# A change to a kernel

A Trainium2 kernel in raw Bass. Each change is traced through the code before it is run; then its result is given, and at the end why.

## The inputs

From the reference program:

~~~python
D_MODEL = 1024
BATCH = 1
SEQ = 256
DEPTH = 1
CHUNK = 64
NORM_EPS = 1e-5
SB_HEADS = 8
SB_HEAD_DIM = 64
SB_WIDTH = SB_HEADS * SB_HEAD_DIM
Q_BLOCK = 128
POOL_WINDOWS = (2, 4, 8, 16)
POOL_GROUPS = len(POOL_WINDOWS)
POOL_GROUP_DIM = 128
POOL_WIDTH = POOL_GROUPS * POOL_GROUP_DIM
MIX_WIDTH = SB_WIDTH + POOL_WIDTH
IN_PROJ_WIDTH = 3 * SB_WIDTH + POOL_WIDTH
N_EXPERTS = 32
TOP_K = 4
D_FF = D_MODEL
SWIGLU_LIMIT = 7.0
SWIGLU_ALPHA = 1.702
EXPERT_BLOCK = 256
kernel_name = "stickbreak_pool_hybrid_moe"
_drawn_inputs = setup_inputs
def setup_inputs(seed: int = 0) -> dict:
    key = jax.random.key(seed)
    ks = jax.random.split(key, 17)
    f32 = jnp.float32
    nrm = lambda k, shape, s: jax.random.normal(k, shape, f32) * s
    L = DEPTH
    return {
        "x": jax.random.normal(ks[0], (BATCH, SEQ, D_MODEL), f32),
        "norm1_g": 1.0 + nrm(ks[1], (L, D_MODEL), 0.02),
        "w_in": nrm(ks[2], (L, D_MODEL, IN_PROJ_WIDTH), D_MODEL ** -0.5),
        "sb_norm_g": 1.0 + nrm(ks[3], (L, SB_WIDTH), 0.02),
        "w_pool": nrm(ks[4], (L, POOL_GROUPS, POOL_GROUP_DIM, POOL_GROUP_DIM), POOL_GROUP_DIM ** -0.5),
        "pool_scale": 1.0 + nrm(ks[5], (L, POOL_GROUPS, POOL_GROUP_DIM), 0.02),
        "w_out": nrm(ks[6], (L, MIX_WIDTH, D_MODEL), MIX_WIDTH ** -0.5),
        "norm2_g": 1.0 + nrm(ks[7], (L, D_MODEL), 0.02),
        "w_router": nrm(ks[8], (L, D_MODEL, N_EXPERTS), D_MODEL ** -0.5),
        "b_router": nrm(ks[9], (L, N_EXPERTS), 0.01),
        "w_gate_up": nrm(ks[10], (L, N_EXPERTS, D_MODEL, 2 * D_FF), D_MODEL ** -0.5),
        "b_gate_up": nrm(ks[11], (L, N_EXPERTS, 2 * D_FF), 0.02),
        "w_down": nrm(ks[12], (L, N_EXPERTS, D_FF, D_MODEL), D_FF ** -0.5),
        "b_down": nrm(ks[13], (L, N_EXPERTS, D_MODEL), 0.02),
        "final_norm_g": 1.0 + nrm(ks[14], (D_MODEL,), 0.02),
    }
def setup_inputs(seed=0):
    import zlib
    import numpy as np
    out = dict(_drawn_inputs(seed))
    spreads = {}
    factors = {'b_router': 2.869, 'b_gate_up': 6.653, 'b_down': 7.547, 'final_norm_g': 2.869}
    for name, (base, spread) in spreads.items():
        noise = np.random.default_rng([zlib.crc32(name.encode()), seed]).standard_normal(out[name].shape)
        drawn = base * np.exp(spread * noise) if base else spread * noise
        out[name] = __import__('jax').numpy.asarray(drawn.astype(out[name].dtype))
    for name, factor in factors.items():
        out[name] = (out[name] * factor).astype(out[name].dtype)
    return out
~~~

## The kernel

This version passes the check below. Parts that the changes do not touch are left out, as marked.

~~~python
from contextlib import ExitStack
import concourse.bass as bass
from concourse import mybir
F32 = mybir.dt.float32
I32 = mybir.dt.int32
BF16 = mybir.dt.bfloat16
ALU = mybir.AluOpType
ACT = mybir.ActivationFunctionType
AX_X = mybir.AxisListType.X
P = 128
EPS = 1e-5
TOP_K = 4
# ... lines 13 to 15 left out
SLOTS = 64
SENTINEL = 2.0e38
TAKEN = 3.0e38
def build(nc, x, norm1_g, w_in, sb_norm_g, w_pool, pool_scale, w_out, norm2_g, w_router, b_router,
          w_gate_up, b_gate_up, w_down, b_down, final_norm_g, out):
    _, S, D = x.shape
    NIN = w_in.shape[2]
    _, NE, _, F2 = w_gate_up.shape
    F = F2 // 2
    SBW = sb_norm_g.shape[1]
    _, NG, GC, _ = w_pool.shape
    HD = 64
    TT = S // P
    KD = D // P
    KF = F // P
    NPAIR = SBW // P
    HALF = 512
    assert (S, D, F, NIN, NE, SBW, NG, GC) == (256, 1024, 1024, 2048, 32, 512, 4, 128)
    CHUNK = 2048
    RING = 16
    UP_CHUNKS = KD
    DOWN_CHUNKS = KF // 2
    PER_EXPERT = UP_CHUNKS + DOWN_CHUNKS
    BODY = 4
    FIRST = 8
    NLOOP = (NE - FIRST) // BODY
# ... lines 42 to 67 stand in the diff
    LAST_SINGLE = 40
    rows = {
        "wgu": w_gate_up.rearrange("l e d f -> (l e d) f"),
        "wd": w_down.rearrange("l e f d -> (l e f) d"),
        "bgu": b_gate_up.rearrange("l e (r c) -> (l e) r c", c=HALF),
    }
    with ExitStack() as ctx:
        def sb(name, shape, dt=F32):
            return ctx.enter_context(nc.sbuf_tensor(name, shape, dt))
        def sem(name):
            return ctx.enter_context(nc.semaphore(name))
# ... lines 79 to 94 left out
        def part(lo, n, a=None):
            v = area[:, lo:lo + n]
            return v if a is None else v.rearrange("p (a b) -> p a b", a=a)
# ... lines 98 to 107 left out
        xT = part(0, 1024, KD)
# ... lines 109 to 112 left out
        wide = sb("wide", [P, D])
# ... lines 114 to 125 left out
        wrouter = sb("wrouter", [P, KD, NE])
# ... lines 127 to 129 left out
        vecs = sb("vecs", [16, P])
        vecT = sb("vecT", [P, 24])
        ident = sb("ident", [P, P])
        masks = sb("masks", [P, 4 * P])
        negtri, negones, before, headmean = [masks[:, P * i:P * (i + 1)] for i in range(4)]
# ... lines 135 to 137 left out
        ones = sb("ones", [P, P], BF16)
        before_b = sb("before_b", [P, P], BF16)
# ... lines 140 to 146 stand in the diff
        edge = sb("edge", [P, NG, 16])
        gate = sb("gate", [P, TT, NE])
# ... lines 149 to 153 left out
        acc = ctx.enter_context(nc.psum_tensor("acc", [P, TT, D], F32))
        bank = [acc[:, b // 2, (b % 2) * HALF:(b % 2 + 1) * HALF] for b in range(4)]
# ... lines 156 to 158 left out
        def d_step(src, k):
            lo = (k // 2) * 2 * P
            return src[:, lo + k % 2:lo + 2 * P:2]
        BG, BU, BY, BM = bank[4], bank[5], bank[6], bank[7]
        x_in = [sem(f"x_in{i}") for i in range(TT)]
        vecs_in = [sem(f"vecs_in{i}") for i in range(4)]
# ... lines 165 to 173 stand in the diff
        chunks_used = sem("chunks_used")
        gain_ok = sem("gain_ok")
        row_c, sel_ok = sem("row_c"), sem("sel_ok")
        out_done = sem("out_done")
        consts, ones_c, pool_c, iota_f, edge_c = map(sem, ("consts", "ones_c", "pool_c", "iota_f", "edge_c"))
        vec_t, vec_c, g1_c = sem("vec_t"), sem("vec_c"), sem("g1_c")
        warm = sem("warm")
        ssq, rtd, rinv, xn_ok = map(sem, ("ssq", "rtd", "rinv", "xn_ok"))
        tr, tr_c, tr_a, wrouter_c = map(sem, ("tr", "tr_c", "tr_a", "wrouter_c"))
        qk_ok, v_ok, u_ok, wo_half = map(sem, ("qk_ok", "v_ok", "u_ok", "wo_half"))
        q_c, k_c, v_c, v2_c, u_c = map(sem, ("q_c", "k_c", "v_c", "v2_c", "u_c"))
        win_add, win_out, mix_ok = map(sem, ("win_add", "win_out", "mix_ok"))
        z_ok, t1, t2, t3, l_add, l_ok, zc_ok, a_exp, a_ok, o_ok, o_c, sq_ok, ms_ok = map(
            sem, ("z_ok", "t1", "t2", "t3", "l_add", "l_ok", "zc_ok", "a_exp", "a_ok", "o_ok", "o_c",
                  "sq_ok", "ms_ok"))
        hs_rt, hs_inv, sbn = map(sem, ("hs_rt", "hs_inv", "sbn"))
        pool_ok, poolT_ok = sem("pool_ok"), sem("poolT_ok")
        wo_ok, x2_ok = sem("wo_ok"), sem("x2_ok")
        lp_ok, lp_c, g0_ok, x0_ok = map(sem, ("lp_ok", "lp_c", "g0_ok", "x0_ok"))
        lg_ok, lg_c, mx, ntop, t8, mr, mask_ok, ex_ok, exm_ok, den, gate_ok = map(
            sem, ("lg_ok", "lg_c", "mx", "ntop", "t8", "mr", "mask_ok", "ex_ok", "exm_ok", "den",
                  "gate_ok"))
        maskb_ok, rank_ok, rank_c, cnt_m, flag_ok, gtab_ok, gT_ok, gT_c, bd_ok = map(
            sem, ("maskb_ok", "rank_ok", "rank_c", "cnt_m", "flag_ok", "gtab_ok", "gT_ok", "gT_c",
                  "bd_ok"))
        pick_ok, info_ok, info_c, scat_ok, ga_ok, gb_ok, xa_ok, xb_ok = map(
            sem, ("pick_ok", "info_ok", "info_c", "scat_ok", "ga_ok", "gb_ok", "xa_ok", "xb_ok"))
        gc_ok, uc_ok, sig_ok, t_ok, h_ok, hT_ok, hT_c, y_lo, y_hi, comb_ok = map(
            sem, ("gc_ok", "uc_ok", "sig_ok", "t_ok", "h_ok", "hT_ok", "hT_c",
                  "y_lo", "y_hi", "comb_ok"))
        n_up, n_y, n_acc = map(sem, ("n_up", "n_y", "n_acc"))
        pre_ok, gain_c, y30, y31, *last_in = map(
# ... lines 206 to 211 stand in the diff
            if slot >= RING:
                return part((slot - RING + 1) * CHUNK, 2 * CHUNK)
            return ring[:, slot * CHUNK:(slot + 2) * CHUNK]
# ... lines 215 to 220 stand in the diff
            lo = s * D + half * HALF
            return place(slot)[:, lo:lo + HALF]
        OUT_PARTS = [(0, 0, 0, HALF), (0, 1, HALF, HALF), (1, 2, 0, HALF), (1, 3, HALF, 2 * P),
# ... lines 224 to 229 stand in the diff
            for tt in range(TT):
                sp.dma_start(xres[:, tt, :], x[0, tt * P:(tt + 1) * P, :]).then_inc(x_in[tt], 16)
            for k in range(KD):
                sp.dma_start(w_qk[:, k, :], w_in[0, k * P:(k + 1) * P, 0:2 * SBW]).then_inc(
                    wqk_in[k], 16)
            for w, col, done in ((w_v, 2 * SBW, wv_in), (w_u, 3 * SBW, wu_in)):
# ... lines 236 to 262 stand in the diff
                    sp.wait_ge(qk_ok, 1)
                elif s == 4:
                    sp.wait_ge(v_ok, 1)
                elif s == 6:
                    sp.wait_ge(u_ok, 2)
                elif s == RING:
                    sp.wait_ge(z_ok, NPAIR)
                    sp.wait_ge(o_ok, NPAIR)
                    sp.wait_ge(pool_ok, 2)
                elif s == RING + 2:
                    sp.wait_ge(ms_ok, NPAIR)
                elif s in (8, 10):
                    sp.wait_ge(wo_half, 1 + (s - 8) // 2)
                elif s == 11:
# ... lines 277 to 301 stand in the diff
                        sp.wait_ge(chunks_used, last_use(m0 + c) + 1)
# ... lines 303 to 311 stand in the diff
                for r in range(BODY):
                    load_expert(i * BODY + (FIRST + BODY + r), r * PER_EXPERT)
            base = NE - BODY
            for r in range(2):
                load_expert(base + r, r * PER_EXPERT)
            base *= PER_EXPERT
            for r, c, m in LAST_LOADS:
                if m is None:
                    load_two(base // PER_EXPERT + 2 + r, c, RING + c - 4)
                elif m < LAST_SINGLE:
                    sp.wait_ge(chunks_used, base + m + 2 - RING)
                    load_two(base // PER_EXPERT + 2 + r, c, slot_of(m))
                else:
                    for n in range(2):
                        sp.wait_ge(chunks_used, base + m + n + 1 - RING)
                        src = rows_of(NE - 1, c + n, 1)
                        dst = place(slot_of(m) + n).rearrange("p (s f) -> p s f", s=src.shape[1])
                        sp.dma_start(dst, src).then_inc(
                            last_in[(m - LAST_SINGLE) // 2] if n else chunk_in[slot_of(m) // 2], 16)
            sp.wait_ge(fin, 1)
            sp.dma_start(out[0, 0:P, :], xn[:, 0, :]).then_inc(out_done, 16)
            sp.wait_ge(fin, 2)
            sp.dma_start(out[0, P:2 * P, HALF:D], xn[:, 1, HALF:D]).then_inc(out_done, 16)
            sp.wait_ge(out_done, 48)
        @block.gpsimd
        def _(pool):
            g = nc.gpsimd
            g.memset(ident[:], 0.0).then_inc(pool_c, 1)
# ... lines 340 to 361 left out
            for gr in range(NG):
                pool.wait_ge(u_c, gr // 2 + 1)
                src = uT[:, gr, :]
                for lev in range(gr + 1):
# ... lines 366 to 370 left out
                    dst = win[lev % 2]
# ... lines 372 to 374 left out
                    src = dst
        @block.scalar
        def _(act):
            a = nc.scalar
            for i, (src, lo, n) in enumerate(((norm1_g, 0, 8), (sb_norm_g, 8, 4),
                                              (pool_scale, 12, 4))):
                v = src[0, :, :] if len(src.shape) == 3 else src.rearrange("l (r c) -> (l r) c", c=P)
                act.dma_start(vecs[lo:lo + n, :], v).then_inc(vecs_in[i], 16)
# ... lines 383 to 400 left out
            act.dma_start(wrouter[:].rearrange("p (c s) e -> p c s e", s=2), w_router[0].rearrange(
                "(c p s) e -> p c s e", p=P, s=2)).then_inc(
# ... lines 403 to 412 stand in the diff
            for b in range(2):
                a.activation(qkT[:, 2 * b:2 * b + 2, :],
# ... lines 415 to 478 left out
            a.activation(stat[:, 6:7], stat[:, 4:5], ACT.Sqrt, scale=1.0 / D, bias=epsc[:]).then_inc(rtd, 1)
# ... lines 480 to 483 left out
            a.activation(stat[:, 9:10], stat[:, 5:6], ACT.Copy, scale=1.0 / D, bias=EPS).then_inc(ssq, 1)
# ... lines 485 to 488 left out
            a.activation(xn[:, 1, HALF:D], xres[:, 1, HALF:D], ACT.Square,
                         accum_out=stat[:, 8:9]).then_inc(ssq, 1)
            act.wait_ge(ssq, 6)
            a.activation(stat[:, 7:8], stat[:, 8:9], ACT.Sqrt, scale=1.0 / D,
                         bias=stat[:, 9:10]).then_inc(rtd, 1)
            for tt in range(TT):
# ... lines 495 to 500 stand in the diff
                for c in range(2):
                    act.wait_ge(gain_ok, c + 1)
                    a.activation(fgrow[:, c * HALF:(c + 1) * HALF], (BY, BU)[c][:], ACT.Copy).then_inc(
# ... lines 504 to 507 left out
            def fast_hidden(e, dst=hidT):
                act.wait_ge(hT_ok, e + 1)
                a.activation(dst, BG[:].rearrange("p (j t) -> p j t", j=4), ACT.Copy).then_inc(hT_c, 1)
            def rows_out(used, r):
                act.wait_ge(chunks_used, used)
                lo = (r % 2) * SLOTS
                a.activation(ypair[lo:lo + SLOTS, 0:HALF], BY[0:SLOTS, :], ACT.Copy).then_inc(y_lo, 1)
            def fast_expert(e, r, gains=False):
                fast_sigmoid(e)
                if gains:
                    last_gains()
# ... lines 519 to 525 stand in the diff
                            act.wait_ge(gc_ok, n)
                            a.activation(BG[:], gatec, ACT.Sigmoid, scale=ALPHA).then_inc(sig_ok, 1)
                            act.wait_ge(hT_ok, n)
                            a.activation(hidT_all[:, 4 * hf:4 * hf + 4, :],
# ... lines 530 to 535 stand in the diff
                fast_sigmoid(0)
                fast_hidden(0)
# ... lines 538 to 544 stand in the diff
                    for r in range(2):
                        fast_expert(q * 2 + (2 + r), r)
# ... lines 547 to 554 left out
                act.wait_ge(chunks_used, NE * PER_EXPERT - DOWN_CHUNKS)
                a.activation(ylast(0, 0), BY[0:SLOTS, :], ACT.Copy).then_inc(y30, 1)
                act.wait_ge(chunks_used, NE * PER_EXPERT)
                a.activation(ylast(1, 0), BM[0:SLOTS, :], ACT.Copy).then_inc(y31, 1)
            for tt in range(TT):
# ... lines 560 to 565 left out
                a.activation(stat[:, 10 + tt:11 + tt], stat[:, 8 + tt:9 + tt], ACT.Sqrt,
                             scale=1.0 / D, bias=epsc[:]).then_inc(frt, 1)
# ... lines 568 to 571 left out
            act.dma_start(out[0, P:2 * P, 0:HALF], xn[:, 1, 0:HALF]).then_inc(out_done, 16)
        @block.vector
        def _(dve):
# ... lines 575 to 787 left out
            def gathered(q, p, kh, ready, done, src=BM):
                dve.wait_ge(ready, q + 1)
                v.tensor_tensor(xT[:, 4 * kh:4 * kh + 4, :],
                                src[:].rearrange("p (k t) -> p k t", k=4),
                                G2[:, 4 * kh:4 * kh + 4].unsqueeze(2).to_broadcast([P, 4, P]),
                                ALU.mult).then_inc(done, 1)
# ... lines 794 to 805 left out
            def gathered_first(k, n, src, ready, nth, done):
                dve.wait_ge(ready, nth)
                lo = k % 4 * P
                v.tensor_tensor(xT[:, k:k + n, :],
                                src[:, lo:lo + n * P].rearrange("p (k t) -> p k t", k=n),
                                G2[:, k:k + n].unsqueeze(2).to_broadcast([P, n, P]),
                                ALU.mult).then_inc(done, 1)
# ... lines 813 to 823 left out
            for tt in range(TT):
                v.tensor_scalar(gate[:, tt, :], exm[:, tt, :], stat[:, 14 + tt:15 + tt], None,
# ... lines 826 to 828 left out
            for tt in range(TT):
                v.tensor_copy(gtab[:, tt, 0:NE // 2, 0:2],
# ... lines 831 to 837 stand in the diff
                dve.wait_ge(ready[0], ready[1])
                v.tensor_scalar(gatec, gbank[:], LIMIT, None, ALU.min).then_inc(gc, 1)
                if before_up is not None:
# ... lines 841 to 845 left out
                                       op1=ALU.mult).then_inc(tm, 1)
                dve.wait_ge(tm, n)
# ... lines 848 to 854 stand in the diff
                        v.tensor_tensor(b, b, xres[:, tt, hf * HALF:(hf + 1) * HALF], ALU.add).then_inc(
                            pre_ok, 1)
            def rows_out(e, r, used=None):
                dve.wait_ge(chunks_used, (e + 1) * PER_EXPERT if used is None else used)
                lo = (r % 2) * SLOTS
                v.tensor_copy(ypair[lo:lo + SLOTS, HALF:D], BY[SLOTS:P, :]).then_inc(y_hi, 1)
# ... lines 861 to 890 left out
            def last_pair():
# ... lines 892 to 896 left out
                dve.wait_ge(chunks_used, used + DOWN_CHUNKS)
                v.tensor_copy(ylast(0, 1), BY[SLOTS:P, :]).then_inc(y30, 1)
                dve.wait_ge(chunks_used, used + 2 * DOWN_CHUNKS)
                v.tensor_copy(ylast(1, 1), BM[SLOTS:P, :]).then_inc(y31, 1)
            def first_pair():
                pick_rows(1)
                swiglu(1, (chunks_used, UP_CHUNKS), BG, BU, gc_ok, uc_ok, sig_ok, t_ok, h_ok)
                scatter_matrix(0, 0)
# ... lines 905 to 913 stand in the diff
                add_x2()
                rows_out(1, 1)
                gathered(1, 1, 1, gb_ok, xb_ok)
            def fast_pair(q, p):
# ... lines 918 to 923 left out
                swiglu(2 * q + 2, (chunks_used, q * (2 * PER_EXPERT) + (PER_EXPERT + UP_CHUNKS)), BG, BU, gc_ok, uc_ok, sig_ok, t_ok, h_ok)
                choose_bias(2 * q + 2)
                gathered(q + 1, 1 - p, 0, ga_ok, xa_ok)
# ... lines 927 to 932 stand in the diff
                                    ALU.mult).then_inc(diag_ok, 1)
                for tt in range(TT):
                    for dst, lo, n in ((many[0], 0, 4), (many[1], 4, 2), (many[2], 6, 2)):
                        kh, k = lo // 4, lo % 4
                        dve.wait_ge(tr, 10 + 2 * tt + kh)
                        v.tensor_tensor(
                            dst[:, :, tt * P:(tt + 1) * P],
# ... lines 940 to 946 stand in the diff
                        v.tensor_tensor(rows, rows, bank[2 * tt + hf], ALU.add).then_inc(n_acc, 1)
                with dve.Fori(0, NE) as e:
                    for tt in range(TT):
                        for hf in range(2):
                            swiglu(e * 4 + (2 * tt + hf + 1), (n_up, e * 2 + (tt + 1)), bank[hf],
# ... lines 952 to 957 left out
                        for hf in range(2):
                            v.scalar_tensor_tensor(
                                out=xres[:, tt, hf * HALF:(hf + 1) * HALF], in0=bank[5 + hf][:],
                                scalar=gate[:, tt, bass.ds(e, 1)],
                                in1=xres[:, tt, hf * HALF:(hf + 1) * HALF], op0=ALU.mult,
                                op1=ALU.add).then_inc(n_acc, 1)
                dve.wait_ge(n_acc, 4 * NE + 4)
                for tt in range(TT):
                    v.tensor_copy(acc[:, tt, :], xres[:, tt, :]).then_inc(sum_ok, 1)
# ... lines 967 to 973 stand in the diff
                fast_pair(1, 1)
                with dve.Fori(0, NE // BODY - 2) as i:
# ... lines 976 to 985 left out
            v.tensor_tensor(xres[:, 1, 0:HALF], bank[2], fgrow[:, 0:HALF], ALU.mult).then_inc(fmul, 1)
# ... lines 987 to 990 left out
            v.scalar_tensor_tensor(out=xn[:, 1, HALF:D], in0=bank[3], scalar=stat[:, 11:12],
                                   in1=fgrow[:, HALF:D], op0=ALU.mult, op1=ALU.mult).then_inc(fin, 1)
        @block.tensor
        def _(pe):
            t = nc.tensor
            def mm(o, l, r, start=False, stop=False):
                return t.matmul(o, l, r, start=start, stop=stop, skip_group_check=True)
# ... lines 998 to 1005 left out
            t.transpose(bank[0][:, 0:16], vecs[:], ident[0:16, 0:16]).then_inc(vec_t, 1)
# ... lines 1007 to 1022 left out
            for k in range(KD):
# ... lines 1024 to 1029 left out
                for c in range(8):
                    m = mm(bank[c // 2][:, (c % 2) * S:(c % 2 + 1) * S],
                           w_qk[:, k, c * P:(c + 1) * P], hT[:, k, :],
                           start=(k == 0 and c % 2 == 0), stop=(k == KD - 1 and c % 2 == 1))
            m.then_inc(qk_ok, 1)
            def project_v(steps):
# ... lines 1036 to 1043 stand in the diff
                if k == KD - 1:
# ... lines 1045 to 1052 stand in the diff
                               start=(k == 0 and c % 2 == 0), stop=(k == KD - 1 and c % 2 == 1))
                if k == KD - 1:
# ... lines 1055 to 1092 left out
            def map_pooled(b):
                if b == 0:
                    pe.wait_ge(wpool_in, 16)
                for g in (2 * b, 2 * b + 1):
                    pe.wait_ge(mix_ok, g + 1)
                    m = mm(bank[6 + b][:, (g % 2) * S:(g % 2 + 1) * S], wpool[:, g, :],
# ... lines 1099 to 1106 stand in the diff
                else:
                    pe.wait_ge(sbn, r + 1)
                for tt, b, lo, w in OUT_PARTS[n:n + parts]:
                    m = mm(bank[b][:, 0:w], mixT[r][:, tt * P:(tt + 1) * P], w_o[:, k, lo:lo + w],
# ... lines 1111 to 1195 left out
            logits((6, 7)).then_inc(lg_ok, 1)
# ... lines 1197 to 1206 left out
            mm(bank[2][:, 2 * NE:3 * NE], ones[:], mask_b[:, 1, :], stop=True).then_inc(rank_ok, 1)
# ... lines 1208 to 1212 left out
            def gather(q, kh, free, done):
# ... lines 1214 to 1221 left out
                m.then_inc(done, 1)
            def gather_first(lo, n, dst, done, used=0):
                for k in range(lo, lo + n):
                    for tt in range(TT):
# ... lines 1226 to 1228 left out
                        if used and k == lo and tt == 0:
                            m.then_inc(chunks_used, used)
                m.then_inc(done, 1)
            add_bias(BU, 64)
            pe.wait_ge(pickr_ok, 1)
            gather_first(0, 1, BM, g0_ok)
# ... lines 1235 to 1248 stand in the diff
                    pe.wait_ge(chunk_in[slot // 2], i * between + 16 * loads_of(m, False))
                return slot
            ring_at = {(r, c + n): m if m is None else m + n for r, c, m in LAST_LOADS for n in range(2)}
            def last_slot(r, c):
                m = ring_at[r, c]
                if m is None:
                    pair = (RING + c - 4) // 2
                    pe.wait_ge(chunk_in[pair], 16 * (signals(pair) + 1))
# ... lines 1257 to 1260 left out
                return chunk_wait(NLOOP - 1, m, False)
# ... lines 1262 to 1273 left out
            def up_step(i, n, body0, k, cols, banks=(BG, BU)):
                slot = chunk_wait(i, n, body0)
                for gu, b in enumerate(banks):
                    for hf in range(2):
                        m = mm(b[hf * SLOTS:(hf + 1) * SLOTS, :], xT[:, k, cols],
                               up_w(slot, gu, hf), stop=(k == KD - 1))
                return m
            pe.wait_ge(x0_ok, 1)
            for k in range(EARLY):
# ... lines 1283 to 1291 stand in the diff
            def turn_hidden(e):
                pe.wait_ge(h_ok, e + 1)
                for j in range(4):
                    m = t.transpose(BG[:, j * P:(j + 1) * P], upc[:, j::4], ident[:])
                m.then_inc(hT_ok, 1)
            def first_pair():
                first = [slice(0, SLOTS), slice(SLOTS, 2 * SLOTS)]
                gather_first(2, 2, bank[1], ga_ok, EARLY)
                pe.wait_ge(x0_ok, 2)
                for k in range(EARLY, KD):
# ... lines 1302 to 1310 left out
                    up_step(0, k, True, k, first[0]).then_inc(chunks_used, 1)
# ... lines 1312 to 1314 left out
                for k in range(KD):
# ... lines 1316 to 1324 left out
                    up_step(0, UP_CHUNKS + k, True, k, first[1], bank[0:2]).then_inc(chunks_used, 1)
                pe.wait_ge(hT_c, 1)
                for c in range(DOWN_CHUNKS):
                    if c == 2:
                        turn_hidden(1)
                    down_step(c, chunk_wait(0, 2 * UP_CHUNKS + c, True))
                pe.wait_ge(uc_ok, 2)
                pe.wait_ge(gT_c, 1)
# ... lines 1333 to 1337 left out
                for c in range(DOWN_CHUNKS):
                    if c == 2:
                        gather(1, 1, xa_ok, gb_ok)
                    down_step(c, chunk_wait(0, 2 * UP_CHUNKS + DOWN_CHUNKS + c, True), hid1)
            def down_step(c, slot, src=hidT, dst=BY):
                for s in range(2):
                    f = 2 * c + s
                    half, j = f // 4, f % 4
# ... lines 1346 to 1374 left out
            def last_pair():
                e = NE - 2
                def up(r):
                    for k in range(KD):
                        slot = last_slot(r, k)
# ... lines 1380 to 1410 left out
            def fast_expert(i, r, q, p, body0, last=False):
# ... lines 1412 to 1422 left out
                for k in range(KD):
                    if second and k == 4:
                        pe.wait_ge(xb_ok, q + 1)
                    up_step(i, m0 + k, body0, k, cols).then_inc(chunks_used, 1)
# ... lines 1427 to 1445 left out
                for c in range(DOWN_CHUNKS):
                    down_step(c, chunk_wait(i, m0 + UP_CHUNKS + c, body0))
# ... lines 1448 to 1460 left out
            with pe.Else():
                turn_gates()
                pe.wait_ge(gT_c, 1)
# ... lines 1464 to 1474 left out
                def all_tokens(i, r, first, last=False):
                    e = r if first else i * BODY + (FIRST + r)
# ... lines 1477 to 1483 stand in the diff
                    for tt in range(TT):
                        for b in range(4):
                            lo = 64 * (b // 2)
                            col = SLOTS * (b % 2)
                            m = mm(bank[b][:], sel[lo:lo + 64, col:col + 1].to_broadcast([64, P]),
                                   bias[lo:lo + 64, :], start=True)
                            if used and tt == 0 and b == 0:
                                m.then_inc(chunks_used, used)
                        for k in range(KD):
                            slot = at(k)
# ... lines 1494 to 1497 left out
                        m.then_inc(n_up, 1)
# ... lines 1499 to 1508 left out
                        for f in range(KF):
                            slot = at(UP_CHUNKS + f // 2)
# ... lines 1511 to 1542 left out
~~~

## The check

Each version is built for the chip and then run in the instruction-level simulator with its race detector on. The run must end, and the outputs must be finite and agree with the reference within bounds. A version can fail by a data race, a semaphore race, a deadlock, NaN or inf, wrong values, a read of memory that it has not written, or a refusal by the build. The simulator fills memory that was never written with NaN and refuses most reads of bytes that still belong to an earlier tile.

## Change 1, to the kernel above

~~~diff
--- before.py
+++ after.py
@@ -42,26 +42,31 @@
     PER_BODY = BODY * PER_EXPERT
     EXTRA = 6
     PLACES = RING + EXTRA
-    ORDER = [*range(12, 16), *range(0, 8), *range(RING, RING + 4), *range(8, 12), RING + 4, RING + 5]
-    FIRST_PLACES = [ORDER[n % PLACES] for n in range(FIRST * PER_EXPERT)]
-    NEXT_SLOT = next(p for p in ORDER[FIRST * PER_EXPERT % PLACES:] if p < RING)
+    FRONT, LATE = [12, 13, 14, 15, 0, 1], [RING + 4, RING + 5]
+    BACK = [*range(2, 8), *range(RING, RING + 4), *range(8, 12)]
+    ONCE, SIXTH, ONCE_PLACE = 7, 6, PLACES
+    FIRST_PLACES = FRONT + [RING + 5, ONCE_PLACE] + BACK + LATE
+    FIRST_ROUND = len(FIRST_PLACES)
+    FIRST_PLACES += [(FRONT + BACK + LATE)[n % PLACES] for n in range(FIRST * PER_EXPERT - FIRST_ROUND)]
+    NEXT_SLOT = BACK[0]
+    assert len(FIRST_PLACES) == FIRST * PER_EXPERT and FIRST_PLACES[-1] == FRONT[-1]
     assert PER_BODY % RING == 0 and UP_CHUNKS == 8 and DOWN_CHUNKS == 4
     assert PLACES % 2 == 0 and NEXT_SLOT % 2 == 0 and FIRST % BODY == 0
     def slot_of(n, first=False):
         return FIRST_PLACES[n] if first else (NEXT_SLOT + n) % RING
-    SPLIT = (18, 20, 22)
+    SINGLE = (20, 21, 22, 23, 24, 25)
     FIRST_PAIR = [(r, c) for r in range(2) for c in range(UP_CHUNKS)]
     FIRST_PAIR += [(r, UP_CHUNKS + c) for r in range(2) for c in range(DOWN_CHUNKS)]
-    def signals(pair):
-        return sum(1 + (n in SPLIT) for n in range(0, FIRST * PER_EXPERT, 2)
-                   if slot_of(n, True) // 2 == pair)
+    def signals(pair, chunks=FIRST * PER_EXPERT):
+        return sum(FIRST_PLACES[n] // 2 == pair for n in range(chunks)
+                   if n not in (SIXTH, ONCE) and (n in SINGLE or n % 2 == 0))
     def loads_of(n, first):
         if first:
-            return sum(1 + (m in SPLIT) for m in range(n % PLACES & ~1, n + 1, PLACES))
+            return signals(FIRST_PLACES[n] // 2, (n | 1) + 1)
         return signals(slot_of(n) // 2) + n // RING + 1
-    def last_use(n):
-        return max(m for m in range(FIRST * PER_EXPERT)
-                   if slot_of(m, True) // 2 == slot_of(n) // 2)
+    def last_use(n, first=False):
+        return max(m for m in range(n if first else FIRST * PER_EXPERT)
+                   if slot_of(m, True) // 2 == slot_of(n, first) // 2)
     LAST_LOADS = [(0, c, 24 + c) for c in range(0, 8, 2)]
     LAST_LOADS += [(1, c, 32 + c if c < 4 else None) for c in range(0, 8, 2)]
     LAST_LOADS += [(r, 8 + c, 36 + 4 * r + c) for r in range(2) for c in (0, 2)]
@@ -140,7 +145,7 @@
         mask_b = sb("mask_b", [P, TT, NE], BF16)
         scat = [masks[:, 2 * P:4 * P], wrouter[:].rearrange("p k e -> p (k e)")]
         pick0 = scat[0].rearrange("p (a b) -> p a b", a=TT)
-        gateT, fg = scat[1][:, 0:P], vecs[0:8, :]
+        gateT, bdown, fg = xT[:, 0:2, :], wrouter[:].rearrange("p k e -> p (k e)"), vecs[0:8, :]
         many = [part(0, 4 * S, 4), masks[:].rearrange("p (a b) -> p a b", a=2),
                 small.rearrange("p (a b) -> p a b", a=2)]
         iota = sb("iota", [P, S])
@@ -165,9 +170,8 @@
         wpool_in, wrouter_in, brow_in, bdown_in, fg_in = map(
             sem, ("wpool_in", "wrouter_in", "brow_in", "bdown_in", "fg_in"))
         wqk_in = [sem(f"wqk_in{i}") for i in range(8)]
-        wv_in = [sem(f"wv_in{i}") for i in range(2)]
-        wu_in = [sem(f"wu_in{i}") for i in range(2)]
-        wout_in = [sem(f"wout_in{i}") for i in range(4)]
+        wv_in, wu_in, wout_in = sem("wv_in"), sem("wu_in"), sem("wout_in")
+        six_in, once_in, swap_in = map(sem, ("six_in", "once_in", "swap_in"))
         chunk_in = [sem(f"chunk_in{i}") for i in range(PLACES // 2)]
         pickr_ok, diag_ok, lg_s = map(sem, ("pickr_ok", "diag_ok", "lg_s"))
         bias_in = sem("bias_in")
@@ -206,6 +210,8 @@
             sem, ("pre_ok", "gain_c", "y30", "y31", "last_in0", "last_in1"))
         sum_ok, fsq, frt, finv, fmul, fin, fin_a = map(
             sem, ("sum_ok", "fsq", "frt", "finv", "fmul", "fin", "fin_a"))
+        def once_half(gu):
+            return wide[:] if gu == 0 else part(1024, 1024)
         def pair_place(slot):
             if slot >= RING + 4:
                 return late[:]
@@ -215,6 +221,8 @@
         def place(slot):
             return pair_place(slot & ~1)[:, (slot % 2) * CHUNK:(slot % 2 + 1) * CHUNK]
         def up_w(slot, gu, half):
+            if slot == ONCE_PLACE:
+                return once_half(gu)[:, half * HALF:(half + 1) * HALF]
             lo = gu * F + half * HALF
             return place(slot)[:, lo:lo + HALF]
         def down_w(slot, s, half):
@@ -224,6 +232,13 @@
                      (1, 7, HALF + 2 * P, 2 * P)]
         def head_rms(j):
             return xn[:, 0, S * j:S * (j + 1)]
+        def rows_of(e, c, n):
+            if c < UP_CHUNKS:
+                src = rows["wgu"][bass.ds(e * D + (c // 2) * 2 * P, 2 * P), :]
+                return src.rearrange("(p s) f -> p s f", s=2)[:, c % 2:c % 2 + n, :]
+            c -= UP_CHUNKS
+            src = rows["wd"][bass.ds(e * F + (c // 2) * 4 * P, 4 * P), :]
+            return src.rearrange("(p s) f -> p s f", s=4)[:, 2 * (c % 2):2 * (c % 2) + 2 * n, :]
         block = ctx.enter_context(nc.Block())
         @block.sync
         def _(sp):
@@ -236,27 +251,23 @@
                 for c in range(2):
                     sp.dma_start(w[:, 4 * c:4 * c + 4, :],
                                  w_in[0, c * HALF:(c + 1) * HALF, col:col + SBW].rearrange(
-                                     "(k p) n -> p k n", p=P)).then_inc(done[c], 16)
+                                     "(k p) n -> p k n", p=P)).then_inc(done, 16)
             for c in range(4):
                 row = WO_ROWS[c] * P
                 sp.dma_start(w_o[:, 2 * c:2 * c + 2, :],
                              w_out[0, row:row + 2 * P, :].rearrange("(s p) n -> p s n", s=2)
-                             ).then_inc(wout_in[c], 16)
-            def rows_of(e, c, n):
-                if c < UP_CHUNKS:
-                    src = rows["wgu"][bass.ds(e * D + (c // 2) * 2 * P, 2 * P), :]
-                    return src.rearrange("(p s) f -> p s f", s=2)[:, c % 2:c % 2 + n, :]
-                c -= UP_CHUNKS
-                src = rows["wd"][bass.ds(e * F + (c // 2) * 4 * P, 4 * P), :]
-                return src.rearrange("(p s) f -> p s f", s=4)[:, 2 * (c % 2):2 * (c % 2) + 2 * n, :]
+                             ).then_inc(wout_in, 16)
             def load_two(e, c, s):
                 src = rows_of(e, c, 2)
                 dst = pair_place(s).rearrange("p (s f) -> p s f", s=src.shape[1])
                 sp.dma_start(dst, src).then_inc(chunk_in[s // 2], 16)
-            def load_one(e, c, s):
+            def load_one(e, c, s, done=None):
                 src = rows_of(e, c, 1)
                 dst = place(s).rearrange("p (s f) -> p s f", s=src.shape[1])
-                sp.dma_start(dst, src).then_inc(chunk_in[s // 2], 16)
+                sp.dma_start(dst, src).then_inc(chunk_in[s // 2] if done is None else done, 16)
+            def load_once(gu):
+                sp.dma_start(once_half(gu).unsqueeze(1),
+                             rows_of(*FIRST_PAIR[ONCE], 1)[:, :, gu * F:(gu + 1) * F]).then_inc(once_in, 16)
             def free_first(n):
                 s = slot_of(n, True)
                 if 0 <= s < 4:
@@ -277,25 +288,30 @@
                     sp.wait_ge(wo_ok, 4)
                 elif s == RING + 4:
                     sp.wait_ge(ssq, 6)
-            def first_expert(r):
-                for n in range(r * PER_EXPERT, (r + 1) * PER_EXPERT, 2):
-                    e, c = FIRST_PAIR[n] if r < 2 else (r, n - r * PER_EXPERT)
-                    s = slot_of(n, True)
-                    if n in SPLIT:
-                        for h in range(2):
-                            if n >= PLACES:
-                                sp.wait_ge(chunks_used, n + h + 1 - PLACES)
-                            elif s + h == RING + 5:
-                                continue
-                            else:
-                                free_first(n + h)
-                            load_one(e, c + h, s + h)
-                        continue
-                    if n < PLACES:
-                        free_first(n)
-                    else:
-                        sp.wait_ge(chunks_used, n + 2 - PLACES)
-                    load_two(e, c, s)
+            def chunk(n):
+                return FIRST_PAIR[n] if n < 2 * PER_EXPERT else (n // PER_EXPERT, n % PER_EXPERT)
+            def first_loads():
+                load_one(*chunk(SIXTH), RING + 5, six_in)
+                for n in (0, 2, 4, *range(8, 20, 2)):
+                    free_first(n)
+                    load_two(*chunk(n), slot_of(n, True))
+                load_once(0)
+                for n in (20, 21, 22):
+                    free_first(n)
+                    load_one(*chunk(n), slot_of(n, True))
+                sp.wait_ge(lg_ok, 2)
+                load_once(1)
+                for n in (24, 25):
+                    sp.wait_ge(chunks_used, n - FIRST_ROUND + 1)
+                    load_one(*chunk(n), slot_of(n, True))
+                for n in (26, 28):
+                    sp.wait_ge(chunks_used, last_use(n, True) + 1)
+                    load_two(*chunk(n), slot_of(n, True))
+                sp.wait_ge(chunks_used, SIXTH + 1)
+                load_one(*chunk(23), RING + 5)
+                for n in range(30, FIRST * PER_EXPERT, 2):
+                    sp.wait_ge(chunks_used, last_use(n, True) + 1)
+                    load_two(*chunk(n), slot_of(n, True))
             def load_expert(e, m0, round0=False):
                 for c in range(0, PER_EXPERT, 2):
                     if round0 and m0 + c < RING:
@@ -303,9 +319,7 @@
                     else:
                         sp.wait_ge(chunks_used, e * PER_EXPERT + (c + 1) - (RING - 1))
                     load_two(e, c, slot_of(m0 + c))
-            load_one(*FIRST_PAIR[PLACES - 1], RING + 5)
-            for r in range(FIRST):
-                first_expert(r)
+            first_loads()
             for r in range(BODY):
                 load_expert(FIRST + r, r * PER_EXPERT, True)
             with sp.Fori(0, NLOOP - 2) as i:
@@ -403,10 +417,6 @@
                 wrouter_in, 16)
             act.dma_start(brow[:], b_router.broadcast_to([P, NE])).then_inc(brow_in, 16)
             for r in range(4):
-                lo = HALF * (r % 2)
-                act.dma_start(wide[32 * r:32 * (r + 1), lo:lo + HALF], b_down[0][:, lo:lo + HALF]).then_inc(
-                    bdown_in, 16)
-            for r in range(4):
                 act.dma_start(bias[32 * r:32 * (r + 1), :], rows["bgu"][:, r, :]).then_inc(bias_in, 16)
             act.dma_start(fg, final_norm_g.rearrange("(r c) -> r c", c=P)).then_inc(fg_in, 16)
             act.wait_ge(qk_ok, 1)
@@ -495,6 +505,10 @@
                 act.wait_ge(ntop, tt + 1)
                 a.activation(ex[:, tt, :], lg[:, tt, 0:NE], ACT.Exp,
                              bias=negtop[:, tt:tt + 1]).then_inc(ex_ok, 1)
+            act.wait_ge(lg_ok, 2)
+            for r in range(4):
+                act.dma_start(bdown[32 * r:32 * (r + 1), :], b_down[0][:, 2 * P * r:2 * P * (r + 1)]).then_inc(
+                    bdown_in, 16)
             act.wait_ge(flag_ok, 2)
             crowded = act.value_load(flag[0:1, 0:1], min_val=0, max_val=1)
             def last_gains():
@@ -519,7 +533,7 @@
                 fast_hidden(e)
                 rows_out((e + 1) * PER_EXPERT, r)
             with act.If(crowded):
-                with act.Fori(0, NE) as e:
+                def many_expert(e):
                     for tt in range(TT):
                         for hf in range(2):
                             n = e * 4 + (2 * tt + hf + 1)
@@ -530,6 +544,16 @@
                                          BG[:].rearrange("p (j t) -> p j t", j=4),
                                          ACT.Copy).then_inc(hT_c, 1)
                             act.wait_ge(hT_c, n)
+                def swap(n):
+                    act.dma_start(place(RING + 4).rearrange("p (s f) -> p s f", s=1 if n == ONCE else 2),
+                                  rows_of(*FIRST_PAIR[n], 1)).then_inc(swap_in, 16)
+                act.wait_ge(chunk_in[(RING + 4) // 2], 16)
+                swap(ONCE)
+                many_expert(0)
+                act.wait_ge(n_up, 2)
+                swap(22)
+                with act.Fori(1, NE) as e:
+                    many_expert(e)
                 last_gains()
                 a.activation(stat[:, 15:16], epsc[:], ACT.Sqrt).then_inc(warm, 1)
             with act.Else():
@@ -538,7 +562,6 @@
                 act.wait_ge(hT_c, 1)
                 fast_sigmoid(1)
                 fast_hidden(1, hid1)
-                act.wait_ge(bd_ok, 1)
                 rows_out(2 * UP_CHUNKS + DOWN_CHUNKS, 0)
                 rows_out(2 * PER_EXPERT, 1)
                 with act.Fori(0, NE // 2 - 3) as q:
@@ -831,7 +854,7 @@
                               gate[:, tt, :].rearrange("p (q r) -> p q r", r=2)).then_inc(gtab_ok, 1)
             def gate_rows():
                 dve.wait_ge(gT_ok, 1)
-                v.tensor_copy(gateT, bank[3][:, 0:P]).then_inc(gT_c, 1)
+                v.tensor_copy(gateT, bank[3][:, 0:S].rearrange("p (a b) -> p a b", a=TT)).then_inc(gT_c, 1)
             dve.wait_ge(flag_ok, 2)
             crowded = dve.value_load(flag[0:1, 0:1], min_val=0, max_val=1)
             def swiglu(n, ready, gbank, ubank, gc, uc, sg, tm, hh, before_up=None):
@@ -848,7 +871,7 @@
                 dve.wait_ge(sg, n)
                 v.tensor_tensor(upc, upc, BG[:], ALU.mult).then_inc(hh, 1)
             def add_x2():
-                dve.wait_ge(bd_ok, 1)
+                dve.wait_ge(bd_ok, 8)
                 for tt in range(TT):
                     for hf in range(2):
                         b = bank[2 * tt + hf]
@@ -905,9 +928,11 @@
                 dve.wait_ge(scat_ok, 1)
                 take_info(1)
                 scale_rows(1)
+                dve.wait_ge(chunks_used, UP_CHUNKS + 2)
+                gate_rows()
                 swiglu(2, (chunks_used, 2 * UP_CHUNKS), bank[0], bank[1], gc_ok, uc_ok, sig_ok, t_ok, h_ok)
                 choose_bias(2)
-                dve.wait_ge(bd_ok, 1)
+                dve.wait_ge(bd_ok, 8)
                 rows_out(0, 0, 2 * UP_CHUNKS + DOWN_CHUNKS)
                 gathered(1, 1, 0, ga_ok, xa_ok)
                 scatter_matrix(1, 1, False)
@@ -927,6 +952,7 @@
                 gathered(q + 1, 1 - p, 1, gb_ok, xb_ok)
                 rows_out(2 * q + 1, 1)
             with dve.If(crowded):
+                dve.wait_ge(once_in, 32)
                 gate_rows()
                 for tt in range(TT):
                     v.tensor_scalar(diag[tt], ident[:], stat[:, 6 + tt:7 + tt], None,
@@ -940,7 +966,7 @@
                             bank[4 + 2 * tt + kh][:, k * P:(k + n) * P].rearrange("p (k t) -> p k t", k=n),
                             G2[:, lo:lo + n].unsqueeze(2).to_broadcast([P, n, P]),
                             ALU.mult).then_inc(tr_c, 1)
-                dve.wait_ge(bd_ok, 1)
+                dve.wait_ge(bd_ok, 8)
                 for tt in range(TT):
                     for hf in range(2):
                         rows = xres[:, tt, hf * HALF:(hf + 1) * HALF]
@@ -967,7 +993,6 @@
             with dve.Else():
                 gathered_first(2, 2, bank[1], ga_ok, 1, xa_ok)
                 choose_bias(1)
-                gate_rows()
                 gathered_first(4, 2, BY, g0_ok, 3, x0_ok)
                 gathered_first(6, 2, bank[0], gb_ok, 1, xb_ok)
                 first_pair()
@@ -1036,8 +1061,8 @@
                 for k in steps:
                     if k == 0:
                         pe.wait_ge(vec_c, 2)
-                    if k % 4 == 0:
-                        pe.wait_ge(wv_in[k // 4], 16)
+                    if k == 0:
+                        pe.wait_ge(wv_in, 32)
                     for tt in range(TT):
                         m = mm(bank[4 + tt][:], hT[:, k, tt * P:(tt + 1) * P], w_v[:, k, :],
                                start=(k == 0), stop=(k == KD - 1))
@@ -1045,8 +1070,8 @@
                     m.then_inc(v_ok, 1)
             def project_u(b, steps=range(KD)):
                 for k in steps:
-                    if b == 0 and k % 4 == 0:
-                        pe.wait_ge(wu_in[k // 4], 16)
+                    if b == 0 and k == 0:
+                        pe.wait_ge(wu_in, 32)
                     for c in (2 * b, 2 * b + 1):
                         m = mm(bank[6 + b][:, (c % 2) * S:(c % 2 + 1) * S],
                                w_u[:, k, c * P:(c + 1) * P], hT[:, k, :],
@@ -1099,8 +1124,8 @@
                            uT[:, g, 16:16 + S], start=(g % 2 == 0), stop=(g % 2 == 1))
                 m.then_inc(pool_ok, 1)
             def output(n, k, parts):
-                if k % 2 == 0:
-                    pe.wait_ge(wout_in[k // 2], 16)
+                if k == 0:
+                    pe.wait_ge(wout_in, 64)
                 r = WO_ROWS[k // 2] + k % 2
                 if r >= 4:
                     pe.wait_ge(poolT_ok, r - 3)
@@ -1235,14 +1260,19 @@
             gather_first(1, 1, bank[0], g0_ok)
             def add_b_down():
                 pe.wait_ge(bdown_in, 64)
-                for r in range(4):
+                for n, (tt, r) in enumerate(((0, 0), (0, 2), (1, 1), (1, 3), (1, 0), (1, 2), (0, 1), (0, 3))):
                     rows = slice(32 * r, 32 * (r + 1))
-                    m = mm(bank[r], gateT[rows, :], wide[rows, HALF * (r % 2):HALF * (r % 2 + 1)],
-                           start=True)
-                m.then_inc(bd_ok, 1)
+                    if n == 4:
+                        pe.wait_ge(bd_ok, 4)
+                    mm(acc[:, tt, 2 * P * r:2 * P * (r + 1)], gateT[rows, tt, :], bdown[rows, :],
+                       start=(n < 4)).then_inc(bd_ok, 1)
             def chunk_wait(i, m, first):
                 slot = slot_of(m, first)
-                if first:
+                if first and m == SIXTH:
+                    pe.wait_ge(six_in, 16)
+                elif first and m == ONCE:
+                    pe.wait_ge(once_in, 32)
+                elif first:
                     pe.wait_ge(chunk_in[slot // 2], 16 * loads_of(m, True))
                 else:
                     between = 16 * (PER_BODY // RING)
@@ -1283,9 +1313,10 @@
                 up_step(0, k, True, k, slice(0, SLOTS))
             def turn_gates():
                 pe.wait_ge(gate_ok, 2)
-                for r in range(4):
-                    m = mm(bank[3][32 * r:32 * (r + 1), 0:P], gate[:, r // 2, :], ident[:], start=True,
-                           stop=True)
+                for tt in range(TT):
+                    for r in range(4):
+                        m = mm(bank[3][32 * r:32 * (r + 1), tt * P:(tt + 1) * P], gate[:, tt, :], ident[:],
+                               start=(tt == 0), stop=(tt == TT - 1))
                 m.then_inc(gT_ok, 1)
             pe.wait_ge(flag_ok, 1)
             roomy = pe.value_load(flag[0:1, 1:2], min_val=0, max_val=1)
@@ -1477,7 +1508,14 @@
                     m0 = r * PER_EXPERT
                     def at(c):
                         if first and r < 2:
-                            return chunk_wait(i, FIRST_PAIR.index((r, c)), True)
+                            n = FIRST_PAIR.index((r, c))
+                            if n == ONCE:
+                                pe.wait_ge(swap_in, 16)
+                                return RING + 4
+                            slot = chunk_wait(i, n, True)
+                            if n == 22:
+                                pe.wait_ge(swap_in, 32)
+                            return slot
                         return last_slot(r - 2, c) if last else chunk_wait(i, m0 + c, first)
                     used = (0, UP_CHUNKS, 2 * PER_EXPERT - UP_CHUNKS)[r] if first and r < 3 else PER_EXPERT
                     pe.wait_ge(sel_ok, e + 1)
~~~

### Trace

**Step 1. Hunks in order.**
- Constants: `FIRST_PLACES`, `NEXT_SLOT`, `SINGLE`, `signals`, `loads_of`, `last_use`. They set slots and `chunk_in` counts.
- `gateT` moves to `xT[:, 0:2, :]`. `bdown` takes the bytes of `wrouter`, which `scat[1]` also names.
- Semaphores: `wv_in`, `wu_in`, `wout_in` become single; `six_in`, `once_in`, `swap_in` are new.
- `once_half`, and `up_w` for place 22: `wide` and `part(1024, 1024)`. `rows_of` is hoisted.
- SP: `first_loads` replaces `first_expert`.
- ACT: the `b_down` load moves after `lg_ok` 2; crowded code gains `swap`; `act.wait_ge(bd_ok, 1)` goes.
- DVE: `gate_rows` copies 256 columns and moves to `first_pair`; waits become `bd_ok` 8; crowded code waits `once_in` 32.
- PE: weight waits, `add_b_down`, `chunk_wait`, `turn_gates`, `at`.

**Step 2. The place table.** Chunks 0–5 go to 12, 13, 14, 15, 0, 1; chunk 6 to 21; chunk 7 to 22. Chunks 8–21 go to 2–7, 16–19, 8–11; 22 and 23 go to 20 and 21. `FIRST_ROUND` is 24. The remaining 72 cycle over 22 places: 24→12, 30→2, 44→20, 46→12, 95→1, as 71 % 22 = 5. The assertion holds and `NEXT_SLOT` is 2, the place after 1.

**Step 3. Do the load counts match the waits?** Pair 6 receives chunk 0 as one load and 24, 25 as two. `loads_of(0)` gives 1, and `loads_of(24)` counts below 26 and gives 3, so 48. Pair 5: 20 and 21 singly, wait 32; chunk 42 gives 48. Pair 10: chunk 6 is excluded because it signals `six_in`; 22 and 23 give 32, 44 gives 48. Each wait on a pair with two loads in flight asks for the full total. Body loads add `n // RING + 1` to the whole `signals(pair)`. The counts agree.

**Step 4. Is a place refilled too early?** Use order in the roomy path is 0–7, 8–15, 16–19, 20–23. Load 24 waits 1, load 25 waits 2. `last_use(26, True)` is 3, wait 4; 28 waits 6; 23 waits 7, after chunk 6 left place 21. 30 waits 10; 44 waits 24, since 23 was last in pair 10. In round 0 of the body, m=0 has slot 2, last held by chunks 74 and 75, wait 76; m=14 has slot 0, wait 96. At m=16 the old formula gives 96+2, exactly after body chunks 0 and 1. First-round places use `free_first`: s=0 and 2 wait `qk_ok`, 4 `v_ok`, 6 `u_ok`, 16 and 18 their own branches, 8 and 10 `wo_half`, 11 `wo_ok`, 20 `ssq` 6. All are reached.

**Step 5. Can SP block PE?** SP stops at `chunks_used` 1 only after 0–22 and both halves of chunk 7 were issued. PE supplies EARLY from `gather_first(2, 2, bank[1], ga_ok, EARLY)`, then one per step. Chunk 22 needs load 23, which needs 7 used chunks, long past. SP also needs `lg_ok` 2. The second logits increment is printed (`logits((6, 7)).then_inc(lg_ok, 1)`); an earlier one would be in omitted lines. This stays open but has no printed contradiction.

**Step 6. Chunk 7's bytes.** `load_once(gu)` writes `[P,1,1024]` from `rows_of(0,7,1)[:, :, gu*F:...]`, shapes equal. Two DMAs give 32, and PE waits 32. `wide` is written without its own wait; formerly ACT filled it with `b_down` unguarded at the start and it stayed live until the bias product, so no one else owned it in that span. The removed ACT wait on `bd_ok` suggests `ypair` may alias `wide`; its write waits `chunks_used` 20, past chunk 7. `part(1024, 1024)` is loaded after `lg_ok` 2. Who else names it is in omitted lines; writers dependent on the first `swiglu` come after `chunks_used` 8 and are safe.

**Step 7. `gateT` over live activations?** Expert 1 reads `xT[:, 0]` and `xT[:, 1]` as chunks 8 and 9. `dve.wait_ge(chunks_used, UP_CHUNKS + 2)` is 10, past both, and expert 0 finished at 8. The next writer is `gathered(1, 1, 0, ...)`, behind `dve.wait_ge(bd_ok, 8)`. PE reads after `gT_c` 1. PE does not need `gT_c` until after expert 0's down steps, so the later copy makes no cycle in the printed order.

**Step 8. `bdown` in `wrouter`.** The four ACT DMAs follow `lg_ok` 2, so the logits reads are finished if that is the final count. Each is [32, 256] into rows 32r, and 8×32 = 256 columns fits. PE waits 64. The overwriter `scatter_matrix(1, 1, False)` follows `bd_ok` 8. That closes it.

**Step 9. `turn_gates` bits.** For each r, tt=0 with start clears bank 3 in quadrant r; tt=1 writes columns 128–255 without start, finds clear bits and overwrites. Contraction is 128 rows, so only column tiles differ, which may share a bank. DVE copies [P,2,128] from 256 columns. Whether other live data sat in columns 128–255 is not printed.

**Step 10. `add_b_down`: row tiles colliding in a bank?** First four: (0,0) bank 0, (0,2) bank 1, (1,1) bank 2, (1,3) bank 3, each with start. Then `pe.wait_ge(bd_ok, 4)`. Next four: bank 2 low, bank 3 low, bank 0 high, bank 1 high, start off. Within each group no bank repeats, and the wait separates groups; the Trainium skill's PSUM page names exactly this hazard between row tiles. The second halves' bits are clear, so they overwrite. Each output takes columns 256r with `bdown` rows 32r and matching gates, so values agree. Banks 0 and 1 are released by `uc_ok` 2, bank 3 by `gT_c`. `add_x2` waits 8.

**Step 11. Merged weight waits.** `wv_in` 32, `wu_in` 32 and `wout_in` 64 are full totals. Each is waited at k=0 only, so the first `output` call must have k=0; the calls are omitted.

**Step 12. Crowded branch.** ACT waits `chunk_in[10]` 16; load 23 cannot add yet, because it needs `chunks_used` 7, given only when r=1 starts after `swap_in` 16. `swap(22)` follows `n_up` 2, when both token tiles have read place 20. PE waits 32 before chunk 22. Averages of 32 tokens per expert against 64 slots make this branch unlikely to run.

**Step 13. Weighing.** Nothing printed fails. The riskiest new access is the gate copy over `xT[:, 0:2, :]`, closed by `dve.wait_ge(chunks_used, UP_CHUNKS + 2)` before and `dve.wait_ge(bd_ok, 8)` after. Remaining doubt lies in unseen users of `part(1024, 1024)` and of bank 3, and in the first `output` call. The forecast is a pass.

Verdict before the run: it passes the check (chance of passing: 80 in 100).

### Result

The version passed the check.

## Why change 1 passed

A near version failed with a data race:

~~~text
PsumBankConflict: PSUM bank conflict (core 0): PE WRITE(acc) and the earlier PE WRITE(acc) both use PSUM bank 2, partitions 0-31, and nothing orders them: the earlier instruction is PE instruction #413 and engine PE is only synchronized with PE instructions through #390. PSUM collision: two Tensor Engine matmuls from different row tiles (stationary operands at SBUF partitions 32 and 0, tiling mode 32x128) write the same PSUM bank quadrant (partitions 0-127 and 0-127) without ordering. The PE array runs different row tiles of one tiling mode concurrently; on trn2 this is NRT error 1004 (PSUM_COLLISION) at 4 or more fp32 columns per matmul and silently wrong sums at 1-2 columns.
[cut]
~~~

From that version to this one:

~~~diff
--- before.py
+++ after.py
@@ -872,5 +872,5 @@
                 v.tensor_tensor(upc, upc, BG[:], ALU.mult).then_inc(hh, 1)
             def add_x2():
-                dve.wait_ge(bd_ok, 1)
+                dve.wait_ge(bd_ok, 8)
                 for tt in range(TT):
                     for hf in range(2):
@@ -933,5 +933,5 @@
                 swiglu(2, (chunks_used, 2 * UP_CHUNKS), bank[0], bank[1], gc_ok, uc_ok, sig_ok, t_ok, h_ok)
                 choose_bias(2)
-                dve.wait_ge(bd_ok, 1)
+                dve.wait_ge(bd_ok, 8)
                 rows_out(0, 0, 2 * UP_CHUNKS + DOWN_CHUNKS)
                 gathered(1, 1, 0, ga_ok, xa_ok)
@@ -967,5 +967,5 @@
                             G2[:, lo:lo + n].unsqueeze(2).to_broadcast([P, n, P]),
                             ALU.mult).then_inc(tr_c, 1)
-                dve.wait_ge(bd_ok, 1)
+                dve.wait_ge(bd_ok, 8)
                 for tt in range(TT):
                     for hf in range(2):
@@ -1263,7 +1263,8 @@
                 for n, (tt, r) in enumerate(((0, 0), (0, 2), (1, 1), (1, 3), (1, 0), (1, 2), (0, 1), (0, 3))):
                     rows = slice(32 * r, 32 * (r + 1))
-                    m = mm(acc[:, tt, 2 * P * r:2 * P * (r + 1)], gateT[rows, tt, :], bdown[rows, :],
-                           start=(n < 4))
-                m.then_inc(bd_ok, 1)
+                    if n == 4:
+                        pe.wait_ge(bd_ok, 4)
+                    mm(acc[:, tt, 2 * P * r:2 * P * (r + 1)], gateT[rows, tt, :], bdown[rows, :],
+                       start=(n < 4)).then_inc(bd_ok, 1)
             def chunk_wait(i, m, first):
                 slot = slot_of(m, first)
~~~

The most fragile place is `add_b_down`. It now makes eight 32-row matmuls, and each of banks 0 to 3 receives two of them from different row tiles: partitions 0 and 32 in banks 0 and 2, partitions 64 and 96 in banks 1 and 3. The Trainium skill's PSUM page says that different row tiles may not write one bank at the same time and that software must order them. The message states the same rule.

The list places one matmul per bank in its first four entries and the other in its last four. `if n == 4: pe.wait_ge(bd_ok, 4)` makes the second four wait for all of the first four, because each matmul now carries `.then_inc(bd_ok, 1)` and no other increment is printed before them. The near version had one increment after the eighth matmul and no wait. Its message names bank 2 and stationary partitions 32 and 0; these are most likely entries (1, 1) and (1, 0), which write opposite halves of bank 2.

`start=(n < 4)` clears each bank once, so the second half overwrites. DVE's waits rose from 1 to 8 with the count. Before change 1, `bank[r]` gave each row tile its own bank.

On a chip. No chip run of this version is shown, and a pass in the simulator leaves that open.

The trace in hindsight. The forecast was right. Step 10 decided it: it listed the bank of all eight matmuls, found each bank used by two row tiles, and closed the hazard with `pe.wait_ge(bd_ok, 4)`. Recounting gives the same values: 24 first-round chunks, chunk 95 at place 1, counts of 1 and 3 loads for chunks 0 and 24, and waits of 98 at m=16. Step 6's owner of `wide` and `part(1024, 1024)` and step 11's first `output` call rested on left-out lines; the pass shows no fault there in this run. Step 9's doubt about bank 3 is settled likewise. Step 12's crowded branch is not shown to have run.

To carry over. When a change splits a product into matmuls whose stationary operands start at different 32-partition rows, list the PSUM bank of each one and check that any two row tiles of one tiling mode sharing a bank quadrant have a completion wait or an explicit drain between them, with every consumer's threshold raised to the new count if increments are added.
